# A change to a kernel

A Trainium2 kernel in raw Bass for eight cores. Each change is traced through the code before it is run; then its result is given, and at the end why.

## The inputs

From the reference program:

~~~python
D_MODEL = 1024
BATCH = 1
SEQ = 1024
DEPTH = 1
HEAD_DIM = D_MODEL // 16
ATTN_HEADS = 8
ATTN_KV_HEADS = 2
ATTN_GROUP = ATTN_HEADS // ATTN_KV_HEADS
ATTN_WIDTH = ATTN_HEADS * HEAD_DIM
KV_WIDTH = ATTN_KV_HEADS * HEAD_DIM
WINDOW = 128
BLOCK = 128
ROPE_THETA = 10000.0
POOL_WINDOWS = (2, 4, 8, 16)
POOL_GROUPS = 4
POOL_WIDTH = D_MODEL - ATTN_WIDTH
POOL_CH = POOL_WIDTH // POOL_GROUPS
MIX_WIDTH = ATTN_WIDTH + POOL_WIDTH
IN_WIDTH = ATTN_WIDTH + 2 * KV_WIDTH + POOL_WIDTH
PEER_HEADS = 8
PEER_N_KEYS = 128
PEER_N_EXPERTS = PEER_N_KEYS * PEER_N_KEYS
PEER_TOPK = 16
PEER_QDIM = 256
PEER_HALF = PEER_QDIM // 2
PEER_CHUNK = 128
DEEPNORM_ALPHA = (2.0 * DEPTH) ** 0.25
DEEPNORM_BETA = (8.0 * DEPTH) ** -0.25
LN_EPS = 1e-5
kernel_name = "hybrid_swa_sink_pool_peer_deepnorm_adaln"
_drawn_inputs = setup_inputs
def setup_inputs(seed: int = 0) -> dict:
    key = jax.random.key(seed)
    ks = jax.random.split(key, 20)
    def nrm(k, shape, s):
        return jax.random.normal(k, shape, jnp.float32) * s
    col_scale = jnp.concatenate([
        jnp.ones((ATTN_WIDTH + KV_WIDTH,), jnp.float32),
        jnp.full((KV_WIDTH + POOL_WIDTH,), DEEPNORM_BETA, jnp.float32)])
    return {
        "x": nrm(ks[0], (BATCH, SEQ, D_MODEL), 1.0),
        "c": nrm(ks[1], (BATCH, D_MODEL), 1.0),
        "w_ada": nrm(ks[2], (DEPTH, D_MODEL, 6 * D_MODEL), 0.1 * D_MODEL ** -0.5),
        "b_ada": nrm(ks[3], (DEPTH, 6 * D_MODEL), 0.02),
        "w_in": nrm(ks[4], (DEPTH, D_MODEL, IN_WIDTH), D_MODEL ** -0.5) * col_scale,
        "attn_sinks": nrm(ks[5], (DEPTH, ATTN_HEADS), 1.0),
        "w_pool": nrm(ks[6], (DEPTH, POOL_GROUPS, POOL_CH, POOL_CH), POOL_CH ** -0.5),
        "pool_scale": 1.0 + nrm(ks[7], (DEPTH, POOL_WIDTH), 0.02),
        "w_out": nrm(ks[8], (DEPTH, MIX_WIDTH, D_MODEL), DEEPNORM_BETA * MIX_WIDTH ** -0.5),
        "ln1_g": 1.0 + nrm(ks[9], (DEPTH, D_MODEL), 0.02),
        "ln1_b": nrm(ks[10], (DEPTH, D_MODEL), 0.02),
        "w_pq": nrm(ks[11], (DEPTH, D_MODEL, PEER_HEADS * PEER_QDIM), D_MODEL ** -0.5),
        "peer_k1": nrm(ks[12], (DEPTH, PEER_N_KEYS, PEER_HALF), PEER_HALF ** -0.5),
        "peer_k2": nrm(ks[13], (DEPTH, PEER_N_KEYS, PEER_HALF), PEER_HALF ** -0.5),
        "peer_u": nrm(ks[14], (DEPTH, PEER_N_EXPERTS, D_MODEL), D_MODEL ** -0.5),
        "peer_v": nrm(ks[15], (DEPTH, PEER_N_EXPERTS, D_MODEL), DEEPNORM_BETA),
        "ln2_g": 1.0 + nrm(ks[16], (DEPTH, D_MODEL), 0.02),
        "ln2_b": nrm(ks[17], (DEPTH, D_MODEL), 0.02),
    }
def setup_inputs(seed=0):
    import zlib
    import numpy as np
    out = dict(_drawn_inputs(seed))
    spreads = {}
    factors = {'attn_sinks': 8.0, 'pool_scale': 3.447, 'ln2_g': 2.86, 'ln2_b': 2.874}
    for name, (base, spread) in spreads.items():
        noise = np.random.default_rng([zlib.crc32(name.encode()), seed]).standard_normal(out[name].shape)
        drawn = base * np.exp(spread * noise) if base else spread * noise
        out[name] = __import__('jax').numpy.asarray(drawn.astype(out[name].dtype))
    for name, factor in factors.items():
        out[name] = (out[name] * factor).astype(out[name].dtype)
    return out
~~~

## The kernel

This version passes the check below. Parts that the changes do not touch are left out, as marked.

~~~python
from contextlib import ExitStack
import concourse.bass as bass
from concourse import mybir
ALU = mybir.AluOpType
ACT = mybir.ActivationFunctionType
AX = mybir.AxisListType
F32 = mybir.dt.float32
U32 = mybir.dt.uint32
CORES = 8
P = 128
D = 1024
DC = D // P
NB = 512
HD = 64
HALF = HD // 2
HEADS, KV_HEADS = 8, 2
QW, KVW = HEADS * HD, KV_HEADS * HD
ROTATED = HEADS + KV_HEADS
POOLS = (2, 4, 8, 16)
PG = len(POOLS)
PW = D - QW
QKV_W = QW + 2 * KVW
IN_W = QKV_W + PW
PEER_HEADS, KEYS, TOPK = 8, 128, 16
HALF_Q = 128
STEPS = PEER_HEADS * TOPK
FIRST = 2
ALPHA = 2.0 ** 0.25
EPS = 1e-5
NEG = -1e30
LOWEST = -3.0e38
RECTS = ((0, 2, 16), (2, 5, 5), (5, 8, 2), (8, 16, 1))
CAND = sum((a1 - a0) * w for a0, a1, w in RECTS)
SHIFT1, SCALE1, GATE1, SHIFT2, SCALE2, GATE2 = range(6)
KIND_ORDER = (SCALE1, SHIFT1, GATE1, SCALE2, SHIFT2, GATE2)
PIECE_J = 2
PIECES = DC // PIECE_J
ROWS = ("ln1_g", "ln1_b", "ln2_g", "ln2_b", GATE1, SCALE2, SHIFT2, GATE2)
ROW = {name: n for n, name in enumerate(ROWS)}
C_IDENT = 0
C_COUNT = C_IDENT + P
C_WIDTH = C_COUNT + CAND
M_MASK = 0
M_BAND = M_MASK + 2 * P
M_COS = M_BAND + PG * 2 * P
M_SIN = M_COS + 2 * HALF
M_WIDTH = M_SIN + 2 * HALF
PREV, OWN = 0, 1
OUT_PARTS = (slice(0, 5 * P), slice(5 * P, D))
SLOT = 2 * D
TILE = P // 2
PAIRED = 120
FOLD_AT = PAIRED + 4
HOT = 16
PER_SLOT = 2
HOT_SLOTS = HOT // PER_SLOT
RING = 15
NORM_AT = 105
UP, PICK, DOWN, MOD = "up", "pick", "down", "modulation"
UP_AFTER = (7, 7, 13, 19, 23, 29, 33, 39)
DOWN_AFTER = tuple(k | 1 for k in range(103, 103 + 2 * HOT_SLOTS, 2))
MOD_AFTER = (59, 65, 71, 77)
GATE_AT = MOD_AFTER[-1] + 3
EARLY_ROUTES, SECOND_ROUTE = 2, 3
ROUTE_AFTER = dict(zip(range(EARLY_ROUTES, PEER_HEADS), (8, 16, 24, 32, 40, 48)))
SOFT_AFTER = {21: (2, 3), 37: (4, 5), 52: (6, 7)}
SHARE_AFTER = {23: (2, 3), 39: (4, 5), 54: (6, 7)}
HALVES_AFTER, TURN_AT, SPREAD_FROM = 54, 55, 57
PAIRS_BY_QUERY = {7: 4}
PICKS_BY_QUERY = 2 * sum(PAIRS_BY_QUERY.values())
SOFT_BY_QUERY = {3: 0}
GELU_AT = UP_AFTER[-1] + 3
ORDERS = (0, 24)
MIXED_FROM = 2
H2_AT = (17,)
INDEX_AT = {11: (2, 3, 0), 19: (3, 2, 1), 27: (4, 3, 2), 35: (5, 2, 3), 43: (6, 2, 3), 51: (7, 2, 3)}
GATES_AT = {25: (2, 3, 2), 41: (4, 2, 3), 55: (6, 3, 4)}
BATCH, GROUP = 4, 32
BATCHES, GROUPS, PER_GROUP = P // BATCH, P // GROUP, GROUP // BATCH
ROW_BUFS = 4
WEIGHT_LAG = 3
COLD = float(KEYS * KEYS)
def ring_order():
    order = [(UP, n) for n, k in enumerate(UP_AFTER) if k < 0]
    for k in range(STEPS):
        order.append((PICK, k))
        order += [(UP, n) for n, after in enumerate(UP_AFTER) if after == k]
        order += [(DOWN, n) for n, after in enumerate(DOWN_AFTER) if after == k]
        order += [(MOD, n) for n, after in enumerate(MOD_AFTER) if after == k]
    return order
ORDER = ring_order()
TURN = {event: n for n, event in enumerate(ORDER)}
def spread_after(b):
    return SPREAD_FROM + 1 * b // 1
def order_of(k):
    return (k // 2 + 1) % len(ORDERS) if k >= MIXED_FROM * TOPK else 0
def arrived(turn):
    return 16 * sum({PICK: 1, MOD: 0}.get(ORDER[n][0], PER_SLOT) for n in range(turn % RING, turn + 1, RING))
def on_vector(kind, n):
    return kind in (SCALE1, SHIFT1, GATE1, SCALE2) or (kind == SHIFT2 and n < PIECES - 1)
def pieces_used(kind, n):
    order = [(k, m) for k in KIND_ORDER for m in range(PIECES) if on_vector(k, m) == on_vector(kind, n)]
    return order.index((kind, n)) + 1
def of_block(tensor, a):
    return tensor.rearrange("p (x a y) -> p x a y", a=4, y=8)[:, :, a, :]
def of_order(tensor, n):
    return tensor.rearrange("p (b f) -> p b f", f=2 * len(ORDERS))[:, :, 2 * (n - 1):2 * n]
def of_mixed(tensor):
    return tensor.rearrange("p (b f) -> p b f", f=2 * len(ORDERS))[:, :, 0:2 * (len(ORDERS) - 1)]
class Chain:
    def __init__(self, eng, sem):
        self.eng, self.sem, self.n = eng, sem, 0
    def step(self, ins):
        ins.then_inc(self.sem, 1)
        self.n += 1
    def wait(self):
        self.eng.wait_ge(self.sem, self.n)
    def link(self, ins):
        self.step(ins)
        self.wait()
def build(nc, d):
    with ExitStack() as ctx:
        sb = lambda n, s, t=F32: ctx.enter_context(nc.sbuf_tensor(n, s, t))
        sem = lambda n: ctx.enter_context(nc.semaphore(n))
        spare = sb("spare", [P, SLOT])
        early, win = sb("early", [P, 4 * SLOT]), sb("w_in_then_mix_then_wpq", [P, 5 * SLOT])
        wout, wada = sb("w_out_then_wpq", [P, 4 * SLOT]), sb("w_ada_pieces", [P, PIECES, PIECE_J, D])
# ... lines 128 to 135 left out
        ada_slot = [wada[:, n, :, :].rearrange("p j n -> p (j n)") for n in range(PIECES)]
        wpq = [s.rearrange("p (j n) -> p j n", j=DC) for s in (*ada_slot[0:3], *in_slot)]
        slots = [ada_slot[3], early[:, 3 * SLOT:4 * SLOT], *out_slot[0:2], spare[:, :], *ada_slot[0:3], *out_slot[2:4], *in_slot]
        hot_w = early[:, 0:HOT * P].rearrange("p (c t) -> p c t", c=HOT)
        uT = early[:, HOT * P:HOT * P + 2 * D].rearrange("p (b j e) -> p b j e", b=2, j=DC)
        one_col = early[:, HOT * P:HOT * P + 2 * GROUP * HOT].rearrange("p (b t c) -> p b t c", b=2, t=GROUP)
        ln2 = early[:, HOT * P:HOT * P + 2 * D].rearrange("p (a n) -> p a n", a=2)
        one_row = early[:, HOT * P + 2 * GROUP * HOT:HOT * P + 2 * GROUP * HOT + ROW_BUFS * BATCH * P].rearrange("p (b t e) -> p b t e", b=ROW_BUFS, t=BATCH)
        h2_last = early[:, 3 * SLOT - D:3 * SLOT]
        at = [0]
        def mix_buffer(width):
            at[0] += width
            return win[:, at[0] - width:at[0]]
        s_all = mix_buffer(HEADS * 2 * P).rearrange("p (h k) -> p h k", h=HEADS)
        rot_a, rot_b, qk = (mix_buffer((ROTATED + KV_HEADS) * HD) for _ in range(3))
        qT = mix_buffer(QW).rearrange("p (j t) -> p j t", t=P)
        kT = mix_buffer(2 * P).rearrange("p (b t) -> p b t", b=2)
        pin = mix_buffer(2 * PW).rearrange("p (b n) -> p b n", b=2)
        at[0] = DC * QKV_W
# ... lines 155 to 159 left out
        ident, count = const[:, C_IDENT:C_IDENT + P], const[:, C_COUNT:C_COUNT + CAND]
# ... lines 161 to 176 left out
        hid, act_u, weight, diag = sb("hid", [P, STEPS]), sb("act_u", [P, STEPS]), sb("weight", [P, STEPS]), sb("diag", [P, 4, P])
# ... lines 178 to 182 left out
        turn_keys, square, key_of_rank, before = (z[:, n * P:(n + 1) * P] for n in range(4))
# ... lines 184 to 194 left out
        ps = ctx.enter_context(nc.psum_tensor("ps", [P, 8 * NB], F32))
        bank = lambda b, n=1: ps[:, b * NB:(b + n) * NB]
# ... lines 197 to 214 left out
        gate_done, gate_ready, scale2_done, shift2_done = sem("gate_done"), sem("gate_ready"), sem("scale2_done"), sem("shift2_done")
        out_done, var_ready, rstd_ready, h2_ready = sem("out_done"), sem("var_ready"), sem("rstd_ready"), sem("h2_ready")
        h2_turned, h2T_ready, x1_ready = sem("h2_turned"), sem("h2T_ready"), sem("x1_ready")
        q_done, qT_ready, key_scores_done, score_ready = sem("q_done"), sem("qT_ready"), sem("key_scores_done"), sem("score_ready")
        top_ready, soft_done, route_ready, gates_ready = sem("top_ready"), sem("soft_done"), sem("route_ready"), sem("gates_ready")
        hid_ready, gelu_done, weight_ready, diag_ready = sem("hid_ready"), sem("gelu_done"), sem("weight_ready"), sem("diag_ready")
        by_pick_taken = sem("by_pick_taken")
        late_row_copied = sem("late_row_copied")
        spare_clear = sem("spare_clear")
        order_ready, h2_turn_done, h2_moved = sem("order_ready"), sem("h2_turn_done"), sem("h2_moved")
        index_turned, index_moved, index_ready = sem("index_turned"), sem("index_moved"), sem("index_ready")
        gates_turned, gates_moved = sem("gates_turned"), sem("gates_moved")
        gate2_in = [sem(f"gate2_in{n}") for n in range(PIECES)]
        slot_free, out_ready = sem("slot_free"), sem("out_ready")
        square_ready, norms_done, rank_ready, hot_keys_done, up_ready = sem("square_ready"), sem("norms_done"), sem("rank_ready"), sem("hot_keys_done"), sem("up_ready")
        u_turned, uT_ready, hot_hid_done, hot_gelu_done = sem("u_turned"), sem("uT_ready"), sem("hot_hid_done"), sem("hot_gelu_done")
        halves_ready, by_pick_turned, row_ones_ready = sem("halves_ready"), sem("by_pick_turned"), sem("row_ones_ready")
        spread_done, hot_w_ready, down_ready = sem("spread_done"), sem("hot_w_ready"), sem("down_ready")
        tile_ready, paired_copied = sem("tile_ready"), sem("paired_copied")
# ... lines 234 to 236 left out
        def _(sp):
            def load_kind(kind, first=0, end=PIECES):
                for n in range(first, end):
                    if kind != KIND_ORDER[0]:
                        before = KIND_ORDER[KIND_ORDER.index(kind) - 1]
                        sp.wait_ge(ada_by_dve if on_vector(before, n) else ada_by_pe, pieces_used(before, n))
                    sp.dma_start(wada[:, n, :, :], d["w_ada"][kind, n]).then_inc(ada_in[n], 16)
            sp.dma_start(c_col[:, :], d["c"]).then_inc(c_in, 16)
# ... lines 245 to 268 left out
            for n in range(PIECES):
                turn = TURN[MOD, n]
                sp.wait_ge(slot_free, turn - RING + 1)
                sp.dma_start(slots[turn % RING].rearrange("p (j n) -> p j n", j=PIECE_J), d["w_ada"][GATE2, n]).then_inc(gate2_in[n], 16)
            for n, cols in enumerate(OUT_PARTS):
                sp.wait_ge(out_ready, n + 1)
# ... lines 275 to 277 left out
        def _(pool):
# ... lines 279 to 290 left out
            def root(n):
                pool.wait_ge(var_ready, n + 1)
                nc.gpsimd.tensor_tensor(rstd[:, n, 0:1], rstd[:, n, 1:2], power[:, :], ALU.pow).then_inc(rstd_ready, 1)
            by_half = d["uv"].rearrange("e (a n) -> (e a) n", a=2)
            def slot_of(turn):
# ... lines 296 to 307 left out
                else:
                    pool.wait_ge(slot_free, turn - RING + 1)
                return turn % RING
            def gather_hot(turn, n, index):
                slot = slot_of(turn)
                for c in range(PER_SLOT):
                    pool.indirect_dma_start(slots[slot][:, c * D:(c + 1) * D], None, by_half,
                                            bass.IndirectOffsetOnAxis(ap=index[:, n * PER_SLOT + c:n * PER_SLOT + c + 1], axis=0),
                                            bounds_check=2 * KEYS * KEYS - 1, oob_is_err=False).then_inc(uv_in[slot], 16)
            def gather_pick(turn, k):
                h = k // TOPK
# ... lines 319 to 351 left out
        def _(act):
# ... lines 353 to 357 left out
            def norm_row(n):
                act.wait_ge(row_done, n + 1)
                copy(ln1[:, n, :], bank(4 + 2 * n, 2)).then_inc(row_copied, 1)
# ... lines 361 to 398 left out
            def set_order(dst, src):
                for a in range(4):
                    last = copy(of_block(dst, a), of_block(src, 3 - a))
                last.then_inc(order_ready, 1)
# ... lines 403 to 408 left out
            def copy_query(h):
                act.wait_ge(q_done, h + 1)
                if h >= 2:
                    act.wait_ge(key_scores_done, h - 1)
                copy(peer_qT[:, h % 2, :, :], bank(2 + h % 2)[:, 0:2 * P].rearrange("p (a t) -> p a t", a=2)).then_inc(qT_ready, 1)
            def copy_score(h):
                act.wait_ge(key_scores_done, h + 1)
                copy(score[:, h, :, :], bank(h % 2)[:, 0:2 * KEYS].rearrange("p (a k) -> p a k", a=2)).then_inc(score_ready, 1)
            def softmax(h):
                act.wait_ge(top_ready, h + 1)
                nc.scalar.activation(soft[:, h, :], soft[:, h, :], ACT.Exp, accum_out=soft_sum[:, h, 0:1]).then_inc(soft_done, 1)
            def weights(k):
                act.wait_ge(hid_ready, k + 1)
                nc.scalar.activation(act_u[:, k:k + 1], hid[:, k:k + 1], ACT.Gelu).then_inc(gelu_done, 1)
                act.wait_ge(gelu_done, k + 1)
                if k % TOPK == 0:
                    act.wait_ge(gates_ready, k // TOPK + 1)
                    if k >= MIXED_FROM * TOPK:
                        act.wait_ge(gates_moved, k // TOPK // 2)
                gate_k = (mixed_gates if order_of(k) else gates)[:, k:k + 1]
                copy(weight[:, k:k + 1], act_u[:, k:k + 1], gate_k).then_inc(weight_ready, 1)
                act.wait_ge(weight_ready, k + 1)
                behind = 8 if k < PAIRED else 4
                if k >= behind:
                    act.wait_ge(slot_free, TURN[PICK, k - behind] + 1)
                if k < PAIRED:
                    copy(tile_diag[:, k % 8, :], tile_orders[order_of(k)], weight[:, k:k + 1]).then_inc(diag_ready, 1)
                else:
                    copy(diag[:, k % 4, :], ident_orders[order_of(k)], weight[:, k:k + 1]).then_inc(diag_ready, 1)
            def move_h2(n):
                act.wait_ge(h2_turn_done, n + 1)
                copy(h2_orders[n + 1], bank(0, 2)).then_inc(h2_moved, 1)
            def move_index(h, b, _):
                act.wait_ge(index_turned, h - MIXED_FROM + 1)
                copy(of_mixed(mixed_f[:, h, :]), of_mixed(bank(b)[:, 0:TOPK])).then_inc(index_moved, 1)
            def move_gates(h, b, _):
                act.wait_ge(gates_turned, h // 2)
                copy(of_mixed(mixed_gates[:, h * TOPK:(h + 2) * TOPK]), of_mixed(bank(b)[:, 2 * TOPK:4 * TOPK])).then_inc(gates_moved, 1)
            def turned_rows(c):
                act.wait_ge(u_turned, c + 1)
                if c >= 2:
                    act.wait_ge(hot_hid_done, c - 1)
                copy(uT[:, c % 2, :, :], bank(0, 2).rearrange("p (j e) -> p j e", j=DC)).then_inc(uT_ready, 1)
            def late_norm_row(n):
                act.wait_ge(row_done, 3 + n)
                copy(ln2[:, n, :], bank(0, 2)).then_inc(late_row_copied, 1)
            def hot_gelu(g):
                act.wait_ge(hot_hid_done, 4 * g + 4)
                nc.scalar.activation(hot_w[:, 4 * g:4 * g + 4, :], bank(2 + g % 2).rearrange("p (c t) -> p c t", c=4), ACT.Gelu).then_inc(hot_gelu_done, 1)
# ... lines 458 to 475 left out
            for what, n in ORDER:
# ... lines 477 to 481 left out
                elif what == PICK:
# ... lines 483 to 500 left out
                    if n == PAIRED + 1:
                        act.wait_ge(slot_free, TURN[PICK, PAIRED - 1] + 1)
                        for half in range(2):
                            copy(paired[:, half * D:(half + 1) * D], bank(4 + 2 * half, 2)).then_inc(paired_copied, 1)
        @block.tensor
        def _(pe):
            mm = nc.tensor.matmul
            def bias_row(b, half, row, start):
                return mm(bank(b + half), pick_row[:, row, :], rows[:, half * NB:(half + 1) * NB], start=start, stop=True)
            def add_piece(b, kind, n, start, stop):
                pe.wait_ge(ada_in[n], 16 * (KIND_ORDER.index(kind) + 1))
                for j in range(PIECE_J):
                    for half in range(2):
                        last = mm(bank(b + half), c_rep[:, n * PIECE_J + j, :], wada[:, n, j, half * NB:(half + 1) * NB],
                                  start=(start and j == 0), stop=(stop and j == PIECE_J - 1))
                last.then_inc(ada_by_pe, 1)
            def summed_rows(b, kind, acc, pieces=PIECES):
                pe.wait_ge(ada_by_dve, pieces_used(kind, pieces - 1))
                for half in range(2):
                    last = mm(bank(b + half), ones[:, :], acc[:, half * NB:(half + 1) * NB], start=(pieces == PIECES), stop=True)
                return last
            pe.wait_ge(set_up, 2)
            pe.wait_ge(rep_ready, 2)
            def norm_row(n):
                for half in range(2):
                    last = bias_row(4 + 2 * n if n < 2 else 0, half, n, True)
                last.then_inc(row_done, 1)
# ... lines 528 to 539 left out
            def project(j0, j1, w, *parts):
                for j in range(j0, j1):
                    for b, block_of, src, width in parts:
                        last = mm(bank(b)[:, 0:width], hT[:, j, block_of * P:(block_of + 1) * P], w[:, j, src:src + width],
                                  start=(j == 0), stop=(j == DC - 1))
                return last
# ... lines 546 to 557 left out
            nc.tensor.transpose(bank(3)[:, 0:P], qk[:, QW + KVW:QW + 2 * KVW], ident)
            nc.tensor.transpose(bank(3)[:, P:2 * P], qk[:, QW:QW + KVW], ident).then_inc(qk_turned, 1)
            project(DC - 2, DC, w_pin, (2, OWN, 0, PW)).then_inc(pool_in_done, 1)
            pe.wait_ge(qkT_ready, 1)
# ... lines 562 to 568 left out
            def turn_probs(n):
                pe.wait_ge(probs_ready, n // 2 + 1)
                if n >= 2:
                    pe.wait_ge(pT_ready, n - 1)
                for i in range(4):
                    hd, b = 2 * n + i // 2, i % 2
                    last = nc.tensor.transpose(bank(2 + n % 2)[:, i * P:(i + 1) * P], s_all[:, hd, b * P:(b + 1) * P], ident)
                last.then_inc(pT_done, 1)
# ... lines 577 to 591 left out
            def project_out(js, start):
                for j in js:
                    for half in range(2):
                        last = mm(bank(half), mixT[:, j, :], w_out[:, j, half * NB:(half + 1) * NB], start=(start and j == js[0]), stop=(not start and j == js[-1]))
                return last
# ... lines 597 to 606 left out
            pe.wait_ge(square_ready, 1)
            mm(bank(2)[:, 0:KEYS], ones[:, :], square, start=True, stop=True).then_inc(norms_done, 1)
            project_out(range(4, DC), True)
            pe.wait_ge(x_ready, 1)
            summed_rows(6, GATE1, acc_c).then_inc(gate_done, 1)
            pe.wait_ge(mixa_ready, 1)
            project_out(range(4), False).then_inc(out_done, 1)
            summed_rows(4, SCALE2, acc_d).then_inc(scale2_done, 1)
            pe.wait_ge(rank_ready, 1)
            mm(bank(2)[:, KEYS:KEYS + HOT], turn_keys, key_of_rank[:, 0:HOT], start=True, stop=True).then_inc(hot_keys_done, 1)
            pe.wait_ge(gate_ready, 1)
            add_piece(6, SHIFT2, PIECES - 1, True, False)
# ... lines 619 to 624 left out
            def queries(h):
                e = h % 2
                pe.wait_ge(wpq_in[h], 16)
                if h == 0:
                    pe.wait_ge(h2T_ready, 2)
                if h >= 2:
                    pe.wait_ge(qT_ready, h - 1)
                for a in range(2):
                    for j in range(DC):
                        last = mm(bank(2 + e)[:, a * P:(a + 1) * P], wpq[h][:, j, a * HALF_Q:(a + 1) * HALF_Q], h2T[:, j, :],
                                  start=(j == 0), stop=(j == DC - 1))
                last.then_inc(q_done, 1)
            def key_scores(h):
                e = h % 2
                pe.wait_ge(qT_ready, h + 1)
                if h >= 2:
                    pe.wait_ge(score_ready, h - 1)
                for a in range(2):
                    last = mm(bank(e)[:, a * KEYS:(a + 1) * KEYS], peer_qT[:, e, a, :], keysT[:, a, :], start=True, stop=True)
                last.then_inc(key_scores_done, 1)
            def add_half(k, half):
                slot = slots[TURN[PICK, k] % RING]
                return mm(bank(2 + half), diag[:, k % 4, :], slot[:, D + half * NB:D + (half + 1) * NB], start=False, stop=(k == STEPS - 1))
            def add_expert(k):
                pe.wait_ge(diag_ready, k + 1)
                add_half(k, 0)
                add_half(k, 1).then_inc(slot_free, 1)
            def add_pair(k):
                pe.wait_ge(diag_ready, k + 2)
                for half in range(2):
                    for c in range(2):
                        slot, cols = slots[TURN[PICK, k + c] % RING], slice(c * TILE, (c + 1) * TILE)
                        for r in range(2):
                            rows_r = slice(r * TILE, (r + 1) * TILE)
                            last = mm(bank(4 + 2 * r + half)[cols, :], tile_diag[rows_r, (k + c) % 8, :], slot[rows_r, D + half * NB:D + (half + 1) * NB],
                                      start=(k == 0), stop=(k == PAIRED - 2))
                        if half == 1:
                            last.then_inc(slot_free, 1)
            def fold_pairs():
                pe.wait_ge(paired_copied, 2)
                for half in range(2):
                    for r in range(2):
                        mm(bank(2 + half)[r * TILE:(r + 1) * TILE, :], ident_tile[:, :], paired[:, r * D + half * NB:r * D + (half + 1) * NB], start=False, stop=False)
            def turn_h2(m, k):
                pe.wait_ge(order_ready, 2)
                pe.wait_ge(uT_ready, PER_SLOT * sum(after < k for after in UP_AFTER))
                if m >= 1:
                    pe.wait_ge(h2_moved, m)
                for half in range(2):
                    cols = slice(half * NB, (half + 1) * NB)
                    last = mm(bank(half), ident_orders[m + 1], h2[:, cols], start=True, stop=True)
                last.then_inc(h2_turn_done, 1)
            def small_bank_free(k):
                pe.wait_ge(index_moved, sum(at < k for at in INDEX_AT))
                pe.wait_ge(gates_moved, sum(at < k for at in GATES_AT))
            def turn_index(k, h, b, gelus):
                pe.wait_ge(order_ready, 2)
                pe.wait_ge(route_ready, 2 * (h + 1))
                if gelus:
                    pe.wait_ge(hot_gelu_done, gelus)
                small_bank_free(k)
                if k in GATES_AT:
                    pe.wait_ge(gates_moved, sum(at <= k for at in GATES_AT))
                for n in range(1, len(ORDERS)):
                    last = mm(of_order(bank(b)[:, 0:TOPK], n), ident_orders[n], of_order(expert_f[:, h, :], n), start=True, stop=True)
                last.then_inc(index_turned, 1)
            def turn_gates(k, h, b, gelus):
                pe.wait_ge(gates_ready, h + 2)
                pe.wait_ge(hot_gelu_done, gelus)
                small_bank_free(k)
                for n in range(1, len(ORDERS)):
                    last = mm(of_order(bank(b)[:, 2 * TOPK:4 * TOPK], n), ident_orders[n], of_order(gates[:, h * TOPK:(h + 2) * TOPK], n), start=True, stop=True)
                last.then_inc(gates_turned, 1)
            def turn_rows(c):
# ... lines 699 to 701 left out
                turn = TURN[UP, c // PER_SLOT]
                pe.wait_ge(uv_in[turn % RING], arrived(turn))
                if c == 0:
                    pe.wait_ge(score_ready, PEER_HEADS)
# ... lines 706 to 711 left out
            def hot_hidden(c):
                pe.wait_ge(uT_ready, c + 1)
                if c % 4 == 0:
                    small_bank_free(UP_AFTER[min(c + 1, HOT - 1) // PER_SLOT] + 1)
                if c >= 8 and c % 4 == 0:
                    pe.wait_ge(hot_gelu_done, c // 4 - 1)
                for j in range(DC):
                    last = mm(bank(2 + c // 4 % 2)[:, (c % 4) * P:(c % 4 + 1) * P], uT[:, c % 2, j, :], h2T[:, j, :], start=(j == 0), stop=(j == DC - 1))
                    if c % PER_SLOT == 0 and j == 0:
                        last.then_inc(slot_free, 1)
                last.then_inc(hot_hid_done, 1)
            def turn_by_pick():
                pe.wait_ge(uT_ready, HOT)
                pe.wait_ge(h2_moved, len(H2_AT))
                pe.wait_ge(halves_ready, 1)
                for a, src in enumerate((half_f[:, 0, :], half_f[:, 1, :], shares)):
                    last = nc.tensor.transpose(bank(0)[:, a * P:(a + 1) * P], src, ident)
                last.then_inc(by_pick_turned, 1)
            def spread(b):
                g = b * BATCH // GROUP
                pe.wait_ge(row_ones_ready, b + 1)
                if b == 0:
                    pe.wait_ge(hot_gelu_done, HOT // 4)
                    small_bank_free(STEPS)
                if b % PER_GROUP == 0 and g >= 2:
                    pe.wait_ge(hot_w_ready, g - 1)
                for t in range(b * BATCH, (b + 1) * BATCH):
                    last = mm(bank(2 + g % 2)[:, (t % GROUP) * HOT:(t % GROUP + 1) * HOT], one_row[:, b % ROW_BUFS, t % BATCH, :], one_col[:, g % 2, t % GROUP, :],
                              start=True, stop=True)
                last.then_inc(spread_done, 1)
            def add_hot(n):
                turn = TURN[DOWN, n]
                if n == 0:
                    pe.wait_ge(hot_w_ready, GROUPS)
                pe.wait_ge(uv_in[turn % RING], arrived(turn))
                for c in range(n * PER_SLOT, (n + 1) * PER_SLOT):
                    v_rows = slots[turn % RING][:, (c % PER_SLOT) * D:(c % PER_SLOT + 1) * D]
                    for half in range(2):
                        last = mm(bank(2 + half), hot_w[:, c, :], v_rows[:, half * NB:(half + 1) * NB], start=(c == 0), stop=False)
                last.then_inc(slot_free, 1)
            def add_modulation(n):
                turn = TURN[MOD, n]
                if n == 0:
                    pe.wait_ge(by_pick_taken, 1)
                pe.wait_ge(gate2_in[n], 16)
                for j in range(PIECE_J):
                    for half in range(2):
                        last = mm(bank(half), c_rep[:, n * PIECE_J + j, :], slots[turn % RING][:, j * D + half * NB:j * D + (half + 1) * NB],
                                  start=(n == 0 and j == 0), stop=False)
                last.then_inc(slot_free, 1)
                if n == PIECES - 1:
                    bias_row(0, 0, ROW[GATE2], False)
                    bias_row(0, 1, ROW[GATE2], False).then_inc(gate_done, 1)
            pe.wait_ge(keys_in, 16)
            pe.wait_ge(up_ready, 1)
# ... lines 767 to 777 left out
            for what, n in ORDER[:-2]:
# ... lines 779 to 789 left out
                elif PICKS_BY_QUERY <= n < PAIRED and n % 2 == 1:
                    if n in H2_AT:
                        turn_h2(H2_AT.index(n), n)
                    if n in GATES_AT:
                        turn_gates(n, *GATES_AT[n])
                    if n in INDEX_AT:
                        turn_index(n, *INDEX_AT[n])
                    if n == TURN_AT:
                        turn_by_pick()
                    for b in range(BATCHES):
                        if spread_after(b) in (n - 2, n - 1):
                            spread(b)
                    add_pair(n - 1)
                    if n == NORM_AT:
                        pe.wait_ge(gate_ready, 2)
                        norm_row(2)
                    if n == NORM_AT + 4:
                        pe.wait_ge(late_row_copied, 1)
                        norm_row(3)
                elif n >= PAIRED:
                    add_expert(n)
                    if n == FOLD_AT:
                        fold_pairs()
            pe.wait_ge(diag_ready, STEPS - 1)
            add_half(STEPS - 2, 0)
            pe.wait_ge(diag_ready, STEPS)
            pe.wait_ge(last_v_in, 16)
            add_half(STEPS - 1, 0).then_inc(slot_free, 1)
            add_half(STEPS - 2, 1)
            add_half(STEPS - 1, 1).then_inc(slot_free, 1)
        @block.vector
        def _(dve):
            V = nc.vector
            chain = Chain(dve, dve_chain)
            dve.wait_ge(head_in, 32)
            V.tensor_tensor(ident_tile[:, :], ident[:, 0:TILE], ident[:, TILE:P], ALU.add).then_inc(tile_ready, 1)
            for lo in range(0, P, CAND):
                chain.step(V.tensor_scalar(iota_row[:, lo:min(lo + CAND, P)], count[:, 0:min(CAND, P - lo)], float(lo), None, ALU.add))
# ... lines 828 to 833 left out
            dve.wait_ge(silu_done, 1)
            def sum_chunks(kind, acc, j0=0, j1=DC, init=None):
                for j in range(j0, j1):
                    n, in_piece = j // PIECE_J, j % PIECE_J
# ... lines 838 to 863 left out
            for j in range(DC):
                V.tensor_scalar(hT[:, j, :], hT[:, j, :], mod_col[:, 0, j:j + 1], mod_col[:, 1, j:j + 1], ALU.mult, ALU.add).then_inc(hT_ready, 1)
            dve.wait_ge(mix_in, 64)
            dve.wait_ge(proj_done, 1)
# ... lines 868 to 882 left out
            def scores_and_max(r):
                hs = slice(4 * r, 4 * r + 4)
                dve.wait_ge(scores_done, r + 1)
                V.scalar_tensor_tensor(s_all[:, hs, :], bank(2 * r, 2).rearrange("p (n k) -> p n k", n=4), HD ** -0.5,
                                       mix_const[:, M_MASK:M_MASK + 2 * P].unsqueeze(1).to_broadcast([P, 4, 2 * P]), ALU.mult, ALU.add).then_inc(s_ready, 1)
                dve.wait_ge(s_ready, r + 1)
                chain.link(V.tensor_reduce(small[:, 0, hs], s_all[:, hs, :], AX.X, ALU.max))
                chain.link(V.tensor_tensor(small[:, 0, hs], small[:, 0, hs], sink[:, hs], ALU.max))
                V.tensor_tensor(small[:, 3, hs], sink[:, hs], small[:, 0, hs], ALU.subtract)
                V.tensor_scalar(small[:, 1, hs], small[:, 0, hs], -1.0, None, ALU.mult).then_inc(negm_ready, 1)
            def denominators(r):
                hs = slice(4 * r, 4 * r + 4)
                dve.wait_ge(exp_done, r + 1)
                chain.link(V.tensor_tensor(small[:, 0, hs], small[:, 2, hs], small[:, 3, hs], ALU.add))
                V.reciprocal(small[:, 4, hs], small[:, 0, hs]).then_inc(rden_ready, 1)
# ... lines 898 to 924 left out
            def norm_root(n):
                chain.wait()
                chain.link(V.bn_aggr(mv[:, n, :], stats[:, n, :, :]))
                V.tensor_scalar_add(rstd[:, n, 1:2], mv[:, n, 1:2], EPS).then_inc(var_ready, 1)
            def centred(dst, n, gain):
                return V.scalar_tensor_tensor(dst, z[:, :], mv[:, n, 0:1], gain, ALU.subtract, ALU.mult)
# ... lines 931 to 946 left out
            dve.wait_ge(rstd_ready, 1)
            V.scalar_tensor_tensor(h2[:, :], h2[:, :], rstd[:, 0, 0:1], fold[:, 1, :], ALU.mult, ALU.add).then_inc(h2_ready, 1)
            chain.link(centred(x[:, :], 0, ln1[:, 0, :]))
            V.scalar_tensor_tensor(x[:, :], x[:, :], rstd[:, 0, 0:1], ln1[:, 1, :], ALU.mult, ALU.add).then_inc(x1_ready, 1)
            def route_keys(h):
                dve.wait_ge(score_ready, h + 1)
# ... lines 953 to 973 left out
            def route_picks(h):
                chain.wait()
                chain.link(V.max(top[:, 0:8], cand[:, :]))
                V.max_index(pos_u[:, 0:8], top[:, 0:8], cand[:, :])
                chain.link(V.match_replace(cand_rest[:, :], top[:, 0:8], cand[:, :], LOWEST))
                chain.link(V.max(top[:, 8:16], cand_rest[:, :]))
                chain.step(V.max_index(pos_u[:, 8:16], top[:, 8:16], cand_rest[:, :]))
                V.tensor_scalar(soft[:, h, :], top[:, :], top[:, 0:1], None, ALU.subtract).then_inc(top_ready, 1)
                shape = [P, TOPK, HOT]
                chain.link(V.tensor_tensor(is_hot, keys_f[:, 1, :].unsqueeze(2).to_broadcast(shape), hot_key[:, :].unsqueeze(1).to_broadcast(shape), ALU.is_equal))
                chain.link(V.tensor_reduce(hot_flag[:, :], is_hot, AX.X, ALU.max))
                chain.link(V.scalar_tensor_tensor(keys_f[:, 1, :], hot_flag[:, :], COLD, keys_f[:, 1, :], ALU.mult, ALU.add))
                lo = 0
                for a0, a1, w in RECTS:
                    hi, shape = lo + (a1 - a0) * w, [P, a1 - a0, w]
                    V.scalar_tensor_tensor(cand_e[:, lo:hi].rearrange("p (a b) -> p a b", b=w), keys_f[:, 0, a0:a1].unsqueeze(2).to_broadcast(shape),
                                           float(KEYS), keys_f[:, 1, 0:w].unsqueeze(1).to_broadcast(shape), ALU.mult, ALU.add)
                    lo = hi
                chain.wait()
                chain.link(V.tensor_copy(pos_f[:, :], pos_u[:, :]))
                for k in range(TOPK):
                    last = V.scalar_tensor_tensor(picked[:, k, :], count, pos_f[:, k:k + 1], cand_e[:, :], ALU.is_equal, ALU.mult,
                                                  accum_out=expert_f[:, h, k:k + 1])
                    if k == FIRST - 1:
                        chain.link(last)
                        V.tensor_copy(expert_u[:, h * TOPK:h * TOPK + FIRST], expert_f[:, h, 0:FIRST]).then_inc(route_ready, 1)
                chain.link(last)
                if h == PEER_HEADS - 1:
                    for part in range(2):
                        V.tensor_scalar(last_u[:, part:part + 1], expert_f[:, h, TOPK - 1:TOPK], 2.0, float(part), ALU.mult, ALU.add)
                V.tensor_copy(expert_u[:, h * TOPK + FIRST:(h + 1) * TOPK], expert_f[:, h, FIRST:]).then_inc(route_ready, 1)
            def share(h):
                dve.wait_ge(soft_done, h + 1)
                ks = slice(h * TOPK, (h + 1) * TOPK)
                chain.link(V.reciprocal(soft_sum[:, h, 1:2], soft_sum[:, h, 0:1]))
                chain.link(V.tensor_scalar(shares[:, ks], soft[:, h, :], soft_sum[:, h, 1:2], None, ALU.mult))
                V.scalar_tensor_tensor(gates[:, ks], expert_f[:, h, :], COLD, shares[:, ks], ALU.is_lt, ALU.mult).then_inc(gates_ready, 1)
            def hidden(k):
                turn = TURN[PICK, k]
                dve.wait_ge(uv_in[turn % RING], arrived(turn))
                u = slots[turn % RING][:, 0:D]
                if k == MIXED_FROM * TOPK:
                    dve.wait_ge(h2_moved, len(H2_AT))
                V.scalar_tensor_tensor(u, u, 1.0, h2_orders[order_of(k)], ALU.mult, ALU.mult, accum_out=hid[:, k:k + 1]).then_inc(hid_ready, 1)
            def halves():
                dve.wait_ge(route_ready, 2 * PEER_HEADS)
                V.tensor_scalar(half_u[:, 0, :], expert_u[:, :], 7, KEYS - 1, ALU.logical_shift_right, ALU.bitwise_and)
                chain.link(V.tensor_scalar(half_u[:, 1, :], expert_u[:, :], KEYS - 1, None, ALU.bitwise_and))
                V.tensor_copy(half_f[:, :, :], half_u[:, :, :]).then_inc(halves_ready, 1)
            def take_by_pick():
                dve.wait_ge(by_pick_turned, 1)
                dve.wait_ge(hot_hid_done, HOT)
                V.tensor_copy(by_pick[:, :, :], bank(0)[:, 0:3 * P].rearrange("p (a t) -> p a t", a=3)).then_inc(by_pick_taken, 1)
                dve.wait_ge(by_pick_taken, 1)
            def row_ones(b):
                if b >= ROW_BUFS:
                    dve.wait_ge(spread_done, b - ROW_BUFS + 1)
                shape, ts = [P, BATCH, P], slice(b * BATCH, (b + 1) * BATCH)
                V.tensor_tensor(one_row[:, b % ROW_BUFS, :, :], by_pick[:, 0, ts].unsqueeze(2).to_broadcast(shape), iota_row[:, :].unsqueeze(1).to_broadcast(shape),
                                ALU.is_equal).then_inc(row_ones_ready, 1)
            def col_ones(g):
                if g >= 2:
                    dve.wait_ge(spread_done, (g - 1) * PER_GROUP)
                shape, ts = [P, GROUP, HOT], slice(g * GROUP, (g + 1) * GROUP)
                chain.link(V.tensor_tensor(one_col[:, g % 2, :, :], by_pick[:, 1, ts].unsqueeze(2).to_broadcast(shape), hot_key[:, :].unsqueeze(1).to_broadcast(shape),
                                           ALU.is_equal))
                chain.step(V.tensor_tensor(one_col[:, g % 2, :, :], one_col[:, g % 2, :, :], by_pick[:, 2, ts].unsqueeze(2).to_broadcast(shape), ALU.mult))
            def hot_weight(g):
                if g == 0:
                    dve.wait_ge(hot_gelu_done, HOT // 4)
                dve.wait_ge(spread_done, (g + 1) * PER_GROUP)
                w = hot_w[:, :, g * GROUP:(g + 1) * GROUP].rearrange("p c t -> p t c")
                V.tensor_tensor(w, w, bank(2 + g % 2)[:, 0:GROUP * HOT].rearrange("p (t c) -> p t c", t=GROUP), ALU.mult).then_inc(hot_w_ready, 1)
            def rows_to_load():
                dve.wait_ge(hot_w_ready, GROUPS)
                chain.link(V.tensor_reduce(hot_used[:, :], hot_w[:, :, :], AX.X, ALU.max, apply_absolute_value=True))
                chain.link(V.tensor_scalar(hot_used[:, :], hot_used[:, :], 0.0, 2 * COLD, ALU.is_equal, ALU.mult))
                V.tensor_tensor(down_u[:, :], hot_used[:, :], hot_row[:, :], ALU.add).then_inc(down_ready, 1)
            def route(h):
                route_keys(h)
                route_picks(h)
            route(0)
            route_keys(1)
            share(0)
            dve.wait_ge(h2_ready, 1)
            for k in range(STEPS):
                hidden(k)
                if k == SECOND_ROUTE:
                    route_picks(1)
                if k == SECOND_ROUTE + 2:
                    share(1)
                for h in range(EARLY_ROUTES, PEER_HEADS):
                    if k == ROUTE_AFTER[h]:
                        route_keys(h)
                    if k == ROUTE_AFTER[h] + 1:
                        route_picks(h)
                for h in SHARE_AFTER.get(k, ()):
# ... lines 1071 to 1088 left out
            for half in range(2):
                cols = slice(half * NB, (half + 1) * NB)
                dve.wait_ge(slot_free, len(ORDER) - 1 + half)
                chain.link(V.scalar_tensor_tensor(z[:, cols], gate[:, cols], 1.0, bank(2 + half), ALU.add, ALU.mult))
                chain.link(V.scalar_tensor_tensor(z[:, cols], x[:, cols], ALPHA, z[:, cols], ALU.mult, ALU.add))
# ... lines 1094 to 1097 left out
            for cols in OUT_PARTS:
                V.scalar_tensor_tensor(z[:, cols], z[:, cols], rstd[:, 1, 0:1], ln2[:, 1, cols], ALU.mult, ALU.add).then_inc(out_ready, 1)
def shape_constants(core):
    import numpy as np
# ... lines 1102 to 1123 left out
def kernel(x, c, w_ada, b_ada, w_in, attn_sinks, w_pool, pool_scale, w_out, ln1_g, ln1_b,
# ... lines 1125 to 1128 left out
    def by_chunk(w):
        return np.ascontiguousarray(w.reshape(DC, P, -1).transpose(1, 0, 2))
    def by_piece(w, pieces):
        return np.ascontiguousarray(w.reshape(pieces, DC // pieces, P, -1).transpose(0, 2, 1, 3))
# ... lines 1133 to 1151 left out
    for core in range(CORES):
# ... lines 1153 to 1155 left out
    d = {n: nc.dram_tensor(f"in_{n}_dram", a.shape, mybir.dt.from_np(a.dtype), kind="ExternalInput").ap() for n, a in maps[0].items()}
    d["out"] = nc.dram_tensor("out_dram", (P, D), F32, kind="ExternalOutput").ap()
# ... lines 1158 to 1161 left out
~~~

## The check

Each version is built for the chip and then run in the instruction-level simulator with its race detector on. The run must end, and the outputs must be finite and agree with the reference within bounds. A version can fail by a data race, a semaphore race, a deadlock, NaN or inf, wrong values, a read of memory that it has not written, or a refusal by the build. The simulator fills memory that was never written with NaN and refuses most reads of bytes that still belong to an earlier tile. The race detector takes semaphore waits and drains, with what follows from them, as order. Queue order serves between TensorE's matmuls and transposes, except in the row-tile case below; on another engine it does not order a compute instruction's write after an earlier compute instruction's read, whatever the distance. It also counts as data races, when nothing orders them, two engines on one PSUM bank and 32-partition quadrant, reads included; two matmuls from different row tiles of one tiling mode into one bank and quadrant; and two Pool instructions in which different Q7 cores both read or both write the same 16 partitions, the cores being counted from each operand's start partition. A wait on an engine's compute instruction covers its earlier compute instructions. Most reads of SBUF or PSUM bytes last written under another tensor's name are refused, padding included.

## Change 1, to the kernel above

~~~diff
--- before.py
+++ after.py
@@ -78,6 +78,7 @@
 BATCH, GROUP = 4, 32
 BATCHES, GROUPS, PER_GROUP = P // BATCH, P // GROUP, GROUP // BATCH
 ROW_BUFS = 4
+ON_VECTOR = (94, 98, 102, 106, 110, 114)
 WEIGHT_LAG = 3
 COLD = float(KEYS * KEYS)
 def ring_order():
@@ -94,6 +95,15 @@
     return SPREAD_FROM + 1 * b // 1
 def order_of(k):
     return (k // 2 + 1) % len(ORDERS) if k >= MIXED_FROM * TOPK else 0
+def by_vector(k):
+    return k - k % 2 in ON_VECTOR
+def diags(k):
+    return sum(not by_vector(n) for n in range(k))
+def sums(k):
+    return sum(by_vector(n) for n in range(k))
+def freed_by_vector(turn):
+    what, k = ORDER[turn - 1]
+    return 2 if what == PICK and by_vector(k) else 0
 def arrived(turn):
     return 16 * sum({PICK: 1, MOD: 0}.get(ORDER[n][0], PER_SLOT) for n in range(turn % RING, turn + 1, RING))
 def on_vector(kind, n):
@@ -142,6 +152,7 @@
         ln2 = early[:, HOT * P:HOT * P + 2 * D].rearrange("p (a n) -> p a n", a=2)
         one_row = early[:, HOT * P + 2 * GROUP * HOT:HOT * P + 2 * GROUP * HOT + ROW_BUFS * BATCH * P].rearrange("p (b t e) -> p b t e", b=ROW_BUFS, t=BATCH)
         h2_last = early[:, 3 * SLOT - D:3 * SLOT]
+        vector_sum = early[:, 3 * SLOT - 2 * D:3 * SLOT - D]
         at = [0]
         def mix_buffer(width):
             at[0] += width
@@ -221,6 +232,7 @@
         by_pick_taken = sem("by_pick_taken")
         late_row_copied = sem("late_row_copied")
         spare_clear = sem("spare_clear")
+        vector_sum_done = sem("vector_sum_done")
         order_ready, h2_turn_done, h2_moved = sem("order_ready"), sem("h2_turn_done"), sem("h2_moved")
         index_turned, index_moved, index_ready = sem("index_turned"), sem("index_moved"), sem("index_ready")
         gates_turned, gates_moved = sem("gates_turned"), sem("gates_moved")
@@ -427,6 +439,8 @@
                         act.wait_ge(gates_moved, k // TOPK // 2)
                 gate_k = (mixed_gates if order_of(k) else gates)[:, k:k + 1]
                 copy(weight[:, k:k + 1], act_u[:, k:k + 1], gate_k).then_inc(weight_ready, 1)
+                if by_vector(k):
+                    return
                 act.wait_ge(weight_ready, k + 1)
                 behind = 8 if k < PAIRED else 4
                 if k >= behind:
@@ -646,11 +660,19 @@
                 slot = slots[TURN[PICK, k] % RING]
                 return mm(bank(2 + half), diag[:, k % 4, :], slot[:, D + half * NB:D + (half + 1) * NB], start=False, stop=(k == STEPS - 1))
             def add_expert(k):
-                pe.wait_ge(diag_ready, k + 1)
-                add_half(k, 0)
+                pe.wait_ge(diag_ready, diags(k + 1))
+                freed = freed_by_vector(TURN[PICK, k])
+                if freed:
+                    pe.wait_ge(vector_sum_done, sums(k))
+                first = add_half(k, 0)
+                if freed:
+                    first.then_inc(slot_free, freed)
                 add_half(k, 1).then_inc(slot_free, 1)
             def add_pair(k):
-                pe.wait_ge(diag_ready, k + 2)
+                pe.wait_ge(diag_ready, diags(k + 2))
+                freed = freed_by_vector(TURN[PICK, k])
+                if freed:
+                    pe.wait_ge(vector_sum_done, sums(k))
                 for half in range(2):
                     for c in range(2):
                         slot, cols = slots[TURN[PICK, k + c] % RING], slice(c * TILE, (c + 1) * TILE)
@@ -660,9 +682,13 @@
                                       start=(k == 0), stop=(k == PAIRED - 2))
                         if half == 1:
                             last.then_inc(slot_free, 1)
+                        elif c == 0 and freed:
+                            last.then_inc(slot_free, freed)
             def fold_pairs():
                 pe.wait_ge(paired_copied, 2)
+                pe.wait_ge(vector_sum_done, sums(STEPS))
                 for half in range(2):
+                    mm(bank(2 + half), ident, vector_sum[:, half * NB:(half + 1) * NB], start=False, stop=False)
                     for r in range(2):
                         mm(bank(2 + half)[r * TILE:(r + 1) * TILE, :], ident_tile[:, :], paired[:, r * D + half * NB:r * D + (half + 1) * NB], start=False, stop=False)
             def turn_h2(m, k):
@@ -744,10 +770,15 @@
                 if n == 0:
                     pe.wait_ge(hot_w_ready, GROUPS)
                 pe.wait_ge(uv_in[turn % RING], arrived(turn))
+                freed = freed_by_vector(turn)
+                if freed:
+                    pe.wait_ge(vector_sum_done, sums(DOWN_AFTER[n] + 1))
                 for c in range(n * PER_SLOT, (n + 1) * PER_SLOT):
                     v_rows = slots[turn % RING][:, (c % PER_SLOT) * D:(c % PER_SLOT + 1) * D]
                     for half in range(2):
                         last = mm(bank(2 + half), hot_w[:, c, :], v_rows[:, half * NB:(half + 1) * NB], start=(c == 0), stop=False)
+                        if c % PER_SLOT == 0 and half == 0 and freed:
+                            last.then_inc(slot_free, freed)
                 last.then_inc(slot_free, 1)
             def add_modulation(n):
                 turn = TURN[MOD, n]
@@ -799,7 +830,8 @@
                     for b in range(BATCHES):
                         if spread_after(b) in (n - 2, n - 1):
                             spread(b)
-                    add_pair(n - 1)
+                    if not by_vector(n):
+                        add_pair(n - 1)
                     if n == NORM_AT:
                         pe.wait_ge(gate_ready, 2)
                         norm_row(2)
@@ -810,9 +842,9 @@
                     add_expert(n)
                     if n == FOLD_AT:
                         fold_pairs()
-            pe.wait_ge(diag_ready, STEPS - 1)
+            pe.wait_ge(diag_ready, diags(STEPS - 1))
             add_half(STEPS - 2, 0)
-            pe.wait_ge(diag_ready, STEPS)
+            pe.wait_ge(diag_ready, diags(STEPS))
             pe.wait_ge(last_v_in, 16)
             add_half(STEPS - 1, 0).then_inc(slot_free, 1)
             add_half(STEPS - 2, 1)
@@ -1015,6 +1047,14 @@
                 if k == MIXED_FROM * TOPK:
                     dve.wait_ge(h2_moved, len(H2_AT))
                 V.scalar_tensor_tensor(u, u, 1.0, h2_orders[order_of(k)], ALU.mult, ALU.mult, accum_out=hid[:, k:k + 1]).then_inc(hid_ready, 1)
+            def add_pick(k):
+                dve.wait_ge(weight_ready, k + 1)
+                v_row = slots[TURN[PICK, k] % RING][:, D:2 * D]
+                if k == ON_VECTOR[0]:
+                    V.tensor_scalar(vector_sum, v_row, weight[:, k:k + 1], None, ALU.mult).then_inc(vector_sum_done, 1)
+                else:
+                    dve.wait_ge(vector_sum_done, sums(k))
+                    V.scalar_tensor_tensor(vector_sum, v_row, weight[:, k:k + 1], vector_sum, ALU.mult, ALU.add).then_inc(vector_sum_done, 1)
             def halves():
                 dve.wait_ge(route_ready, 2 * PEER_HEADS)
                 V.tensor_scalar(half_u[:, 0, :], expert_u[:, :], 7, KEYS - 1, ALU.logical_shift_right, ALU.bitwise_and)
@@ -1058,6 +1098,8 @@
             dve.wait_ge(h2_ready, 1)
             for k in range(STEPS):
                 hidden(k)
+                if k >= 1 and by_vector(k - 1):
+                    add_pick(k - 1)
                 if k == SECOND_ROUTE:
                     route_picks(1)
                 if k == SECOND_ROUTE + 2:
~~~

### Trace

1. Hunks in order.
 - `ON_VECTOR` holds six even picks.
 - `by_vector`, `diags`, `sums` and `freed_by_vector` are counting helpers.
 - `vector_sum` is a new view of `early`, and `vector_sum_done` is a new semaphore.
 - `weights(k)` returns before the diagonal for a vector pick.
 - `add_expert` and `add_pair` get new `diag_ready` counts, a wait on `vector_sum_done`, and an extra `slot_free` increment of `freed`.
 - `fold_pairs` adds `ident` times `vector_sum` into banks 2 and 3.
 - `add_hot` gets the same wait and increment.
 - The tensor loop skips `add_pair` for vector pairs, and the tail counts change.
 - `add_pick` is new on the vector engine and runs after the next `hidden`.

2. Which picks. `k - k % 2 in ON_VECTOR` gives 94, 95, 98, 99, 102, 103, 106, 107, 110, 111, 114, 115. Do any use the permuted token order, which `ident` in the fold would not undo? `order_of(k)` is `(k // 2 + 1) % 2`: for 94 it is 48 % 2 = 0, for 103 it is 52 % 2 = 0, for 115 it is 58 % 2 = 0. All even members are 2 mod 4, so all twelve are in order 0. `gate_k` then takes `gates`, and a plain identity is right.

3. `diag_ready`. The scalar engine increments it once per non-vector pick, in order. `add_pair(96)` waits for `diags(98)` = 96; the non-vector picks through 97 number 98 - 2 = 96. `add_pair(104)` waits for `diags(106)` = 100, and 106 - 6 = 100. The tail waits are `diags(127)` = 115 and `diags(128)` = 116. For `add_pair(0)`, `diags(2)` = 2. The counts agree.

4. `slot_free` must still count turns in order. The DOWN events follow picks 103, 105, ..., 117.
 - After 95 comes PICK 96 and after 99 comes PICK 100, so `add_pair` supplies 2 each time.
 - After 103, 107, 111 and 115 come DOWN 0, 2, 4 and 6, so `add_hot` supplies 2.
 - `add_pair(104)` sees DOWN 0 before it, so `freed` is 0. PICK 120 follows 119, so `add_expert` adds nothing extra.
 Six skipped pairs are paid back by six twos, so the total stays `len(ORDER)`, and the final waits at `len(ORDER) - 1 + half` still hold. In `add_pair`, half 0 with c 0 gives the 2, then half 1 gives 1 and 1, so turn order is kept. Every increment comes from one engine, whose matmuls, as the Trainium skill's TensorE page says, complete in program order, so no wait can be met by a competing increment.

5. Is a slot released before the vector engine has read it? Before the 2 is posted, `add_pair(96)` waits for `sums(96)` = 2 (picks 94, 95). `add_hot(0)` waits for `sums(104)` = 6, and `add_hot(6)` for `sums(116)` = 12. `add_pick` increments `vector_sum_done` on the instruction that reads `v_row`. The earlier in-place write of `hidden` is covered by the same wait. Released safely.

6. Diagonal buffers. `weights(118)` waits for `slot_free` past pick 110, which was a vector pick; the 2 for it comes from DOWN 4, issued ahead of `add_pair(118)`. The last real user of buffer 6 was pick 86, long finished by then. `weights(120)` to `weights(122)` look back 4, to 116 to 118. No reuse is exposed.

7. Could the new waits close a cycle? `add_pick(103)` runs after `hidden(104)`, which needs PICK 104 gathered. While the tensor engine sits at `add_hot(0)`, `slot_free` covers pick 101, so equals TURN[102]. PICK 104 sits at TURN[102] + 3 and needs only TURN[102] + 3 - 14. Its gather follows DOWN 0's, whose indices come from `rows_to_load`; `hidden(104)` already needed that order. On the scalar side, `add_pick(103)` needs `weights(103)`, which `add_pair(102)` needed before `add_hot(0)` in the old order too. `late_norm_row(0)` waits for `norm_row(2)` after `add_pair(104)`, which needs diagonals through 105, so it already had to follow `weights(105)`. The printed lines form no ring.

8. `vector_sum` in bytes of `early`, by column: `3 * SLOT - 2 * D` = 4096, to 5120. `hot_w` is 0 to 2048, `uT` and `ln2` are 2048 to 4096, and `h2_last` is 5120 to 6144. `one_row` starts at 2048 + 1024 = 3072 and runs 2048 columns, to 5120. So buffers 2 and 3 of `one_row` share these bytes. Is the last `spread` finished before the first `add_pick`?

9. `spread_after(31)` = 88, so the tensor engine issues the last `spread` at n = 89. The first write of `vector_sum` comes after `hidden(95)`. Neither `weight_ready` at 95 nor the gather of 95 proves the spreads done: `weights(93)` looks back only to pick 85. What would prove it is `hot_weight(3)`, which waits for `spread_done` at 4 * 8 = 32. Its place in the vector loop is left out. It must precede `rows_to_load`, hence `hidden(104)`; the gather for DOWN 0 can run up to 15 turns ahead, from about pick 89, so a call soon after 89 is natural. No printed line puts it later than 94. The name is the same tensor, so the rule on names is met.

10. Operands of `add_pick`. Pick 94 writes `vector_sum` with `tensor_scalar`, so no unwritten byte is read. Pick 95 waits for `sums(95)` = 1, then computes v * weight + sum in place, element by element. Each later one waits for the previous. All SBUF inputs start at partition 0. `weight_ready` covers the scalar engine's write, and `hidden(k)` has already waited for the gather.

11. Fold. It runs after `add_expert(124)`, waits for 12 sums, and adds 128 rows by 512 columns into banks 2 and 3 with `start=False`. The group was opened over all quadrants by `add_hot` with c = 0, so the bits are set and it accumulates. It is a full-height matmul, like `ident_tile` beside it, so row tiles are not mixed. `start=(k == 0)` and `stop=(k == PAIRED - 2)` of the pairs fall on picks 0 and 118, both still on the tensor engine. `norm_row` at 105 and 109 stays outside the skipped branch.

12. Is an increment of 2 on a matmul legal? The overview of the Trainium skill says compute semaphores go up by 1, which leaves a slight doubt; `then_inc` takes a value, and nothing printed shows a refusal.

13. Weighing. Counts, orders, releases and accumulation close. The riskiest new access is the first write of `vector_sum` over `one_row` buffers 2 and 3; the line that closes it is `dve.wait_ge(spread_done, (g + 1) * PER_GROUP)` with g = 3, provided it runs before k = 95. If it did not, a data race would be met first. The forecast is a pass.

Verdict before the run: it passes the check (chance of passing: 77 in 100).

### Result

The version passed the check. It also gave the right result on a Trainium2 chip.

## Why change 1 passed

A near version failed with a data race:

~~~text
RaceCondition: Single-core race (core 0)
WRITE(w_out_then_wpq) without proper synchronization with prior op READ(w_out_then_wpq) which is DVE instruction #667, but this WRITE is only synchronized with DVE instructions through #663. The current op is SDMA packets on SWDGE queue 0 (qPoolDynamic) engines 0,1,2,3,4,5,6,7,8,9,10,11,12,13,14,15 (#141 on engine 0).
[cut]
~~~

From that version to this one:

~~~diff
--- before.py
+++ after.py
@@ -79,5 +79,5 @@
 BATCHES, GROUPS, PER_GROUP = P // BATCH, P // GROUP, GROUP // BATCH
 ROW_BUFS = 4
-ON_VECTOR = (98, 102, 106, 110, 114, 118)
+ON_VECTOR = (94, 98, 102, 106, 110, 114)
 WEIGHT_LAG = 3
 COLD = float(KEYS * KEYS)
@@ -102,4 +102,7 @@
 def sums(k):
     return sum(by_vector(n) for n in range(k))
+def freed_by_vector(turn):
+    what, k = ORDER[turn - 1]
+    return 2 if what == PICK and by_vector(k) else 0
 def arrived(turn):
     return 16 * sum({PICK: 1, MOD: 0}.get(ORDER[n][0], PER_SLOT) for n in range(turn % RING, turn + 1, RING))
@@ -659,5 +662,5 @@
             def add_expert(k):
                 pe.wait_ge(diag_ready, diags(k + 1))
-                freed = 2 if by_vector(k - 1) else 0
+                freed = freed_by_vector(TURN[PICK, k])
                 if freed:
                     pe.wait_ge(vector_sum_done, sums(k))
@@ -668,5 +671,5 @@
             def add_pair(k):
                 pe.wait_ge(diag_ready, diags(k + 2))
-                freed = 2 if by_vector(k - 2) else 0
+                freed = freed_by_vector(TURN[PICK, k])
                 if freed:
                     pe.wait_ge(vector_sum_done, sums(k))
@@ -768,8 +771,13 @@
                     pe.wait_ge(hot_w_ready, GROUPS)
                 pe.wait_ge(uv_in[turn % RING], arrived(turn))
+                freed = freed_by_vector(turn)
+                if freed:
+                    pe.wait_ge(vector_sum_done, sums(DOWN_AFTER[n] + 1))
                 for c in range(n * PER_SLOT, (n + 1) * PER_SLOT):
                     v_rows = slots[turn % RING][:, (c % PER_SLOT) * D:(c % PER_SLOT + 1) * D]
                     for half in range(2):
                         last = mm(bank(2 + half), hot_w[:, c, :], v_rows[:, half * NB:(half + 1) * NB], start=(c == 0), stop=False)
+                        if c % PER_SLOT == 0 and half == 0 and freed:
+                            last.then_inc(slot_free, freed)
                 last.then_inc(slot_free, 1)
             def add_modulation(n):
@@ -1091,6 +1099,6 @@
             for k in range(STEPS):
                 hidden(k)
-                if k >= 2 and by_vector(k - 2):
-                    add_pick(k - 2)
+                if k >= 1 and by_vector(k - 1):
+                    add_pick(k - 1)
                 if k == SECOND_ROUTE:
                     route_picks(1)
~~~

The likeliest place to break was the early return of a ring slot that the vector engine still reads. `freed_by_vector(turn)` looks at the event just before a turn; for DOWN 0 that is PICK 103, so `add_hot(0)` runs `pe.wait_ge(vector_sum_done, sums(DOWN_AFTER[n] + 1))`, that is 6, and posts 2 before its own 1.

The near version had no such lines in `add_hot`; the 2 came only from `add_pair(104)`. Recounted: PICK 102 is turn 114, slot 9, in `w_out_then_wpq`; DOWN 0 is turn 116. After `add_pair(100)` `slot_free` is 114, and `add_hot(0)` made it 115. The gather of PICK 112, turn 129, waits with `pool.wait_ge(slot_free, turn - RING + 1)` for exactly 115. It could overwrite slot 9 before `add_pick(102)` had read it. The message fits: a gather's WRITE, ordered only after DVE instruction #663, against a READ by #667, likely `add_pick(102)`. The same gap followed picks 107, 111 and 115 (not run separately).

The deciding rule comes from the code: `slot_free` is one running count, so every earlier turn whose slot is filled again must be finished before a later turn adds to it.

The trace in hindsight. The forecast was right. Steps 4 and 5 decided it: they recounted `slot_free` through the DOWN events and found the wait ahead of the 2. Step 9 rested on left-out lines, the place of `hot_weight(3)` in the vector loop, and step 13 named that as the riskiest access, although the near version broke at the release checked in steps 4 and 5. Step 7 leaned on partly left-out gather code. The pass settles the doubts of step 9 (no race reported on `one_row`) and step 12 (the build accepts an increment of 2).

To carry over. When a consumer moves to another engine and slots are freed through one running semaphore count, check at every kind of event that can directly follow the moved work that it waits for that engine and pays the owed count before adding its own.
